# Start-up path of x: sharing the PSUM evacuation and squaring between the Vector and Scalar engines, PE warm-up transposes, and an earlier third start job

A Trainium2 kernel in raw Bass, reviewed for correctness before it was run.

## The reference

~~~python
import math
import jax, jax.numpy as jnp
from jax import lax
import numpy as np
D_MODEL = 1024
BATCH = 1
SEQ = 512
DEPTH = 2
DEC_BATCH = 1
DEC_SEQ = 32
PAST_LEN = 256
CHUNK = 64
HEAD_DIM = 64
H_A = 8
H_B = 4
H_C = 16
D_A = H_A * HEAD_DIM
D_B = H_B * 2 * HEAD_DIM
D_C = H_C * HEAD_DIM
IN_AB = 3 * D_A + 3 * D_B
IN_C = 3 * D_C + H_C
A_LEFT_CHUNKS = 8
A_PAST = A_LEFT_CHUNKS * CHUNK
A_BAND = A_PAST + CHUNK
REL_CLIP = 128
D_FF = 2816
N_SUB = 3
MACARON_W = 0.5
Q_BLOCK = 128
EPS = 1e-6
NEG_INF = -1e30
FORGET_BIAS_INIT = 3.0
ATTN_SCALE = HEAD_DIM ** -0.5
kernel_name = 'hybrid_chunk_stream_encoder_step'
def _rmsnorm(x, g):
    x32 = x.astype(jnp.float32)
    y = x32 * lax.rsqrt(jnp.mean(x32 * x32, axis=-1, keepdims=True) + EPS)
    return (y * g.astype(jnp.float32)).astype(x.dtype)
def _swiglu(h, wg, wu, wd):
    return (jax.nn.silu(h @ wg) * (h @ wu)) @ wd
def _alibi_slopes(n):
    return jnp.asarray([2.0 ** (-8.0 * (i + 1) / n) for i in range(n)], jnp.float32)
def _lambda_init(li):
    return 0.8 - 0.6 * math.exp(-0.3 * li)
def _ada(c, w, b):
    mod = jax.nn.silu(c) @ w + b
    return mod.reshape(c.shape[0], N_SUB, 3, c.shape[-1])
def _sub_in(x, mod, i, g_pre):
    return _rmsnorm(x, g_pre) * (1.0 + mod[:, i, 1][:, None]) + mod[:, i, 0][:, None]
def _sub_out(x, mod, i, g_post, out, res_w):
    return x + res_w * (1.0 + mod[:, i, 2][:, None]) * _rmsnorm(out, g_post)
def _blocks(a):
    b, s = a.shape[:2]
    return jnp.moveaxis(a.reshape((b, s // Q_BLOCK, Q_BLOCK) + a.shape[2:]), 1, 0)
def _unblocks(a):
    a = jnp.moveaxis(a, 0, 1)
    return a.reshape((a.shape[0], a.shape[1] * a.shape[2]) + a.shape[3:])
def _band(a):
    b, s = a.shape[:2]
    nc = s // CHUNK
    ap = jnp.pad(a, ((0, 0), (A_PAST, 0), (0, 0), (0, 0)))
    ac = ap.reshape((b, nc + A_LEFT_CHUNKS, CHUNK) + a.shape[2:])
    return jnp.concatenate([ac[:, j:j + nc] for j in range(A_LEFT_CHUNKS + 1)], axis=2)
def _chunk_relpos_core(q, k, v, q_pos, k_pos, valid, table):
    rel = jnp.clip(q_pos[:, None] - k_pos[None, :], -REL_CLIP, REL_CLIP) + REL_CLIP
    bias = table.astype(jnp.float32)[:, rel]
    s = jnp.einsum('bcqhd,bckhd->bchqk', q, k).astype(jnp.float32) * ATTN_SCALE + bias[None, None]
    s = jnp.where(valid[None, :, None, None, :], s, NEG_INF)
    p = jax.nn.softmax(s, axis=-1).astype(v.dtype)
    return jnp.einsum('bchqk,bckhd->bcqhd', p, v)
def _diff_core(q, k, v, q_pos, k_pos, lam, slopes):
    s = jnp.einsum('bqhid,bkhid->bhiqk', q, k).astype(jnp.float32) * ATTN_SCALE
    dist = jnp.abs(q_pos[:, None] - k_pos[None, :]).astype(jnp.float32)
    s = s - slopes[None, :, None, None, None] * dist[None, None, None]
    vis = (k_pos[None, :] // CHUNK) <= (q_pos[:, None] // CHUNK)
    s = jnp.where(vis, s, NEG_INF)
    p = jax.nn.softmax(s, axis=-1)
    attn = (p[:, :, 0] - lam * p[:, :, 1]).astype(v.dtype)
    return jnp.einsum('bhqk,bkhd->bqhd', attn, v)
def _forget_core(q, k, v, dq, dk, q_pos, k_pos):
    s = jnp.einsum('bqhd,bkhd->bhqk', q, k).astype(jnp.float32) * ATTN_SCALE
    s = s + jnp.swapaxes(dq, 1, 2)[..., :, None] - jnp.swapaxes(dk, 1, 2)[..., None, :]
    s = jnp.where(k_pos[None, :] <= q_pos[:, None], s, NEG_INF)
    p = jax.nn.softmax(s, axis=-1).astype(v.dtype)
    return jnp.einsum('bhqk,bkhd->bqhd', p, v)
def _mixer_ab(h, w_in, w_out, relpos, lam_vec, subln, lam_init, cache):
    bsz, t = h.shape[:2]
    proj = h @ w_in
    qa, ka, va, qb, kb, vb = jnp.split(
        proj, [D_A, 2 * D_A, 3 * D_A, 3 * D_A + D_B, 3 * D_A + 2 * D_B], axis=-1)
    qa = qa.reshape(bsz, t, H_A, HEAD_DIM)
    ka = ka.reshape(bsz, t, H_A, HEAD_DIM)
    va = va.reshape(bsz, t, H_A, HEAD_DIM)
    qb = qb.reshape(bsz, t, H_B, 2, HEAD_DIM)
    kb = kb.reshape(bsz, t, H_B, 2 * HEAD_DIM)
    vb = vb.reshape(bsz, t, H_B, 2 * HEAD_DIM)
    lv = lam_vec.astype(jnp.float32)
    lam = jnp.exp(jnp.sum(lv[0] * lv[1])) - jnp.exp(jnp.sum(lv[2] * lv[3])) + lam_init
    slopes = _alibi_slopes(H_B)
    if cache is None:
        nc = t // CHUNK
        valid = (jnp.arange(nc)[:, None] * CHUNK - A_PAST + jnp.arange(A_BAND)[None, :]) >= 0
        out_a = _chunk_relpos_core(qa.reshape(bsz, nc, CHUNK, H_A, HEAD_DIM), _band(ka), _band(va),
                                   A_PAST + jnp.arange(CHUNK), jnp.arange(A_BAND), valid, relpos)
        pos = jnp.arange(t)
        kb4 = kb.reshape(bsz, t, H_B, 2, HEAD_DIM)
        out_b = _unblocks(lax.map(lambda xs: _diff_core(xs[0], kb4, vb, xs[1], pos, lam, slopes),
                                  (_blocks(qb), pos.reshape(-1, Q_BLOCK))))
        w = min(A_PAST, t)
        new = (ka[:, t - w:], va[:, t - w:], kb, vb)
    else:
        cak, cav, cbk, cbv = cache
        past = cbk.shape[1]
        w = cak.shape[1]
        q_pos = past + jnp.arange(t)
        k_pos_a = jnp.concatenate([past - w + jnp.arange(w), q_pos])
        ka_all = jnp.concatenate([cak, ka], axis=1)[:, None]
        va_all = jnp.concatenate([cav, va], axis=1)[:, None]
        out_a = _chunk_relpos_core(qa[:, None], ka_all, va_all, q_pos, k_pos_a,
                                   jnp.ones((1, w + t), dtype=bool), relpos)
        kb_all = jnp.concatenate([cbk, kb], axis=1).reshape(bsz, past + t, H_B, 2, HEAD_DIM)
        vb_all = jnp.concatenate([cbv, vb], axis=1)
        out_b = _diff_core(qb, kb_all, vb_all, q_pos, jnp.arange(past + t), lam, slopes)
        new = (ka, va, kb, vb)
    out_a = out_a.reshape(bsz, t, D_A)
    out_b = (_rmsnorm(out_b, subln) * (1.0 - lam_init)).reshape(bsz, t, D_B)
    return jnp.concatenate([out_a, out_b], axis=-1) @ w_out, new
def _mixer_c(h, w_in, b_f, w_out, cache):
    bsz, t = h.shape[:2]
    proj = h @ w_in
    q, k, v, fl = jnp.split(proj, [D_C, 2 * D_C, 3 * D_C], axis=-1)
    q = q.reshape(bsz, t, H_C, HEAD_DIM)
    k = k.reshape(bsz, t, H_C, HEAD_DIM)
    v = v.reshape(bsz, t, H_C, HEAD_DIM)
    logf = jax.nn.log_sigmoid(fl.astype(jnp.float32) + b_f.astype(jnp.float32))
    if cache is None:
        dcum = jnp.cumsum(logf, axis=1)
        pos = jnp.arange(t)
        out = _unblocks(lax.map(lambda xs: _forget_core(xs[0], k, v, xs[1], dcum, xs[2], pos),
                                (_blocks(q), _blocks(dcum), pos.reshape(-1, Q_BLOCK))))
    else:
        ck, cv, clf = cache
        past = ck.shape[1]
        dpast = jnp.cumsum(clf.astype(jnp.float32), axis=1)
        dpast = dpast - dpast[:, -1:]
        dq = jnp.cumsum(logf, axis=1)
        out = _forget_core(q, jnp.concatenate([ck, k], axis=1), jnp.concatenate([cv, v], axis=1),
                           dq, jnp.concatenate([dpast, dq], axis=1),
                           past + jnp.arange(t), jnp.arange(past + t))
    return out.reshape(bsz, t, D_C) @ w_out, (k, v, logf)
def setup_inputs(seed: int = 0) -> dict:
    key = jax.random.key(seed)
    ks = jax.random.split(key, 32)
    n_even = (DEPTH + 1) // 2
    n_odd = DEPTH // 2
    a_win = min(A_PAST, PAST_LEN)
    def nrm(k, shape, s):
        return jax.random.normal(k, shape, jnp.float32) * s
    return {
        'x_prompt': nrm(ks[0], (BATCH, SEQ, D_MODEL), 1.0),
        'x_sample': nrm(ks[1], (DEC_BATCH, DEC_SEQ, D_MODEL), 1.0),
        'c_prompt': nrm(ks[2], (BATCH, D_MODEL), 1.0),
        'c_sample': nrm(ks[3], (DEC_BATCH, D_MODEL), 1.0),
        'cache_a_k': nrm(ks[4], (n_even, DEC_BATCH, a_win, H_A, HEAD_DIM), 1.0),
        'cache_a_v': nrm(ks[5], (n_even, DEC_BATCH, a_win, H_A, HEAD_DIM), 1.0),
        'cache_b_k': nrm(ks[6], (n_even, DEC_BATCH, PAST_LEN, H_B, 2 * HEAD_DIM), 1.0),
        'cache_b_v': nrm(ks[7], (n_even, DEC_BATCH, PAST_LEN, H_B, 2 * HEAD_DIM), 1.0),
        'cache_c_k': nrm(ks[8], (n_odd, DEC_BATCH, PAST_LEN, H_C, HEAD_DIM), 1.0),
        'cache_c_v': nrm(ks[9], (n_odd, DEC_BATCH, PAST_LEN, H_C, HEAD_DIM), 1.0),
        'cache_c_logf': jax.nn.log_sigmoid(FORGET_BIAS_INIT + nrm(ks[10], (n_odd, DEC_BATCH, PAST_LEN, H_C), 1.0)),
        'w_ada': nrm(ks[11], (DEPTH, D_MODEL, 3 * N_SUB * D_MODEL), 0.1 * D_MODEL ** -0.5),
        'b_ada': nrm(ks[12], (DEPTH, 3 * N_SUB * D_MODEL), 0.02),
        'norm_pre': 1.0 + nrm(ks[13], (DEPTH, N_SUB, D_MODEL), 0.05),
        'norm_post': 1.0 + nrm(ks[14], (DEPTH, N_SUB, D_MODEL), 0.05),
        'ffn_w_gate': nrm(ks[15], (DEPTH, 2, D_MODEL, D_FF), D_MODEL ** -0.5),
        'ffn_w_up': nrm(ks[16], (DEPTH, 2, D_MODEL, D_FF), D_MODEL ** -0.5),
        'ffn_w_down': nrm(ks[17], (DEPTH, 2, D_FF, D_MODEL), D_FF ** -0.5),
        'w_in_ab': nrm(ks[18], (n_even, D_MODEL, IN_AB), D_MODEL ** -0.5),
        'w_out_ab': nrm(ks[19], (n_even, D_A + D_B, D_MODEL), (D_A + D_B) ** -0.5),
        'relpos_a': nrm(ks[20], (n_even, H_A, 2 * REL_CLIP + 1), 0.2),
        'lambda_b': nrm(ks[21], (n_even, 4, HEAD_DIM), 0.1),
        'subln_b': 1.0 + nrm(ks[22], (n_even, 2 * HEAD_DIM), 0.05),
        'w_in_c': nrm(ks[23], (n_odd, D_MODEL, IN_C), D_MODEL ** -0.5),
        'b_f': FORGET_BIAS_INIT + nrm(ks[24], (n_odd, H_C), 0.5),
        'w_out_c': nrm(ks[25], (n_odd, D_C, D_MODEL), D_C ** -0.5),
    }
def reference(x_prompt, x_sample, c_prompt, c_sample,
              cache_a_k, cache_a_v, cache_b_k, cache_b_v, cache_c_k, cache_c_v, cache_c_logf,
              w_ada, b_ada, norm_pre, norm_post, ffn_w_gate, ffn_w_up, ffn_w_down,
              w_in_ab, w_out_ab, relpos_a, lambda_b, subln_b, w_in_c, b_f, w_out_c):
    def run(x, c, sample):
        a_k, a_v, b_k, b_v, c_k, c_v, c_lf = [], [], [], [], [], [], []
        for li in range(DEPTH):
            mod = _ada(c, w_ada[li], b_ada[li])
            h = _sub_in(x, mod, 0, norm_pre[li, 0])
            x = _sub_out(x, mod, 0, norm_post[li, 0],
                         _swiglu(h, ffn_w_gate[li, 0], ffn_w_up[li, 0], ffn_w_down[li, 0]), MACARON_W)
            h = _sub_in(x, mod, 1, norm_pre[li, 1])
            j = li // 2
            if li % 2 == 0:
                cache = (cache_a_k[j], cache_a_v[j], cache_b_k[j], cache_b_v[j]) if sample else None
                out, new = _mixer_ab(h, w_in_ab[j], w_out_ab[j], relpos_a[j], lambda_b[j], subln_b[j],
                                     _lambda_init(li), cache)
                a_k.append(new[0]); a_v.append(new[1]); b_k.append(new[2]); b_v.append(new[3])
            else:
                cache = (cache_c_k[j], cache_c_v[j], cache_c_logf[j]) if sample else None
                out, new = _mixer_c(h, w_in_c[j], b_f[j], w_out_c[j], cache)
                c_k.append(new[0]); c_v.append(new[1]); c_lf.append(new[2])
            x = _sub_out(x, mod, 1, norm_post[li, 1], out, 1.0)
            h = _sub_in(x, mod, 2, norm_pre[li, 2])
            x = _sub_out(x, mod, 2, norm_post[li, 2],
                         _swiglu(h, ffn_w_gate[li, 1], ffn_w_up[li, 1], ffn_w_down[li, 1]), MACARON_W)
        return (x, jnp.stack(a_k), jnp.stack(a_v), jnp.stack(b_k), jnp.stack(b_v),
                jnp.stack(c_k), jnp.stack(c_v), jnp.stack(c_lf))
    y_prompt, p_a_k, p_a_v, p_b_k, p_b_v, p_c_k, p_c_v, p_c_logf = run(x_prompt, c_prompt, False)
    y_sample, s_a_k, s_a_v, s_b_k, s_b_v, s_c_k, s_c_v, s_c_logf = run(x_sample, c_sample, True)
    return (y_prompt, y_sample,
            p_a_k, p_a_v, p_b_k, p_b_v, p_c_k, p_c_v, p_c_logf,
            s_a_k, s_a_v, s_b_k, s_b_v, s_c_k, s_c_v, s_c_logf)
_drawn_inputs = setup_inputs
def setup_inputs(seed=0):
    import zlib
    import numpy as np
    out = dict(_drawn_inputs(seed))
    spreads = {}
    factors = {'relpos_a': 2.927}
    for name, (base, spread) in spreads.items():
        noise = np.random.default_rng([zlib.crc32(name.encode()), seed]).standard_normal(out[name].shape)
        drawn = base * np.exp(spread * noise) if base else spread * noise
        out[name] = __import__('jax').numpy.asarray(drawn.astype(out[name].dtype))
    for name, factor in factors.items():
        out[name] = (out[name] * factor).astype(out[name].dtype)
    return out
~~~

## The kernel before

This version passed the check below.

Parts that the change does not touch are left out, as marked.

~~~python
from contextlib import ExitStack
import numpy as np
import concourse.bass as bass
from concourse import mybir
F32 = mybir.dt.float32
F32R = mybir.dt.float32r
I32 = mybir.dt.int32
ALU = mybir.AluOpType
ACT = mybir.ActivationFunctionType
AX = mybir.AxisListType
P = 128
DM = 1024
KT = DM // P
SEQ, DEC, PAST = 512, 32, 256
TOK = SEQ + DEC
HALF = TOK // 2
NG = 4
GT = HALF // NG
QT = SEQ // P
D_FF = 2816
FT = D_FF // P
HD = 64
REL = 128
NSUB = 6
EPS = 1e-6
NEG = -1e30
LAM_INIT = 0.2
PSLOTS = 4
NRAW, NREG = 4, 3
KIND = ["ffn", "ab", "ffn", "ffn", "c", "ffn"]
JOB = 512
JOB_U = 4
JB = JOB // P
START = (0, 2, 1, 3)
NJOB = 2 * 9 * DM // JOB
HEAD = 3
OUT_PART = {"ab": {1: ((0, 0),), 2: ((0, 1),), 4: ((0, 2),), 5: ((0, 3),), 7: ((0, 4),), 8: ((0, 5),), 10: ((0, 6),),
                   11: ((1, 0),), 12: ((1, 1),), 13: ((1, 2),), 14: ((1, 3), (1, 4)), 15: ((1, 5), (1, 6))},
            "c": {s: ((s // 7, s % 7),) for s in range(14)}}
OUT_LAST = {"ab": 3, "c": 6}
DCH = ((0, 8), (8, 7), (15, 7))
ONCE = {"ffn": 6, "ab": 2, "c": 2}
POOL_X = [(6, 7)] * 6
APART = {"ffn": (7,), "ab": (6, 7), "c": (6, 7)}
NORM_V = [(0, 1)] * 5 + [(0, 1, 2, 3)]
FL_DECAY = 15
STEPS = 14
LIN_STEPS = 12
SCORE_STEPS = {0: 2, 2: 2, 4: 4, 8: 2}
TURN_STEPS = {"a": (4, 8, 11), "c": (4, 8, 11), "b": (5, 9, 11), None: (4, 8, 11)}
GU_JOBS = {0: {f: 4 + i for i, f in enumerate((4, 6, 8, 10, 12, 14, 16, 18))},
           2: {f: 16 + i for i, f in enumerate((4, 7, 10, 13, 16, 19))},
           3: {f: 25 + i for i, f in enumerate((4, 7, 10, 13, 16, 19))},
           5: {4: 34, 8: 35}}
DN_JOBS = {0: {4 * i: 12 + i for i in range(4)}, 2: {5 * i: 22 + i for i in range(3)},
           3: {5 * i: 31 + i for i in range(3)}, 5: {}}
JOB_ORDER = list(START) + list(range(4, NJOB))
JOB_POS = {n: i for i, n in enumerate(JOB_ORDER)}
ITEMS = 2 * HEAD + FT - HEAD
# ... lines 60 to 66 left out
def down_units():
    return [(m, c) for m in range(KT) for c in range(len(DCH))]
class Plan:
    def __init__(self):
# ... lines 71 to 80 left out
    def load(self, name, tiles, split=True, hl=None, behind=None):
        slot = len(self.order) % NRAW
        self.raw_used[slot] += 1
        u = dict(name=name, tiles=tiles, slot=slot, landed=16 * self.raw_used[slot], prev=self.raw_last[slot],
# ... lines 85 to 178 left out
def program(nc, ins, outs):
# ... lines 180 to 184 left out
    U = ws.units
# ... lines 186 to 196 left out
    rel_rows = nc.dram_tensor("rel_rows", (8, 384), F32, kind="Internal").ap()
    rel_scratch = nc.dram_tensor("rel_scratch", (8, P, 384), F32, kind="Internal").ap()
    dec_scratch = nc.dram_tensor("decay_scratch", (16, SEQ + PAST + DEC), F32, kind="Internal").ap()
# ... lines 200 to 213 left out
    with ExitStack() as ctx:
        def sem(name):
            return ctx.enter_context(nc.semaphore(name))
# ... lines 217 to 351 left out
        lin = ctx.enter_context(nc.psum_tensor("lin", [P, 4, 512], F32))
        ps_s = ctx.enter_context(nc.psum_tensor("ps_s", [P, 2, 512], F32))
        ps_t = ctx.enter_context(nc.psum_tensor("ps_t", [P, 512], F32))
        ps_o = ctx.enter_context(nc.psum_tensor("ps_o", [P, 512], F32))
        def pair(a):
            return lin[:, 2 * a:2 * a + 2, 0:HALF]
        def bank(b):
            return lin[:, b, 0:HALF]
        def half(a):
            return slice(a * HALF, (a + 1) * HALF)
        def groups(a):
            return ((0, slice(0, HALF)),) if a == 0 else ((0, slice(HALF, SEQ)), (1, slice(SEQ, TOK)))
        def two(ap):
            return ap.rearrange("p (a n) -> p a n", a=2)
        def stat(b):
            return ps_s[:, 0, b * GT:(b + 1) * GT]
        def root_bank(j, a, n):
            return ps_s[:, 1, 0:HALF] if n == 1 or (j < 0 and a == 1) else ps_t[:, 0:HALF]
        def start_bank(i):
            return (ps_o, lin[:, 1, :], lin[:, 2, :], lin[:, 3, :])[i]
        def start_rows(i):
            return start_w[:, JOB_U * i, 0, :]
        def start_cols(n):
            return start_bank(JOB_POS[n])[:, 0:2 * JB]
        def job_bank(n):
            return (ps_o, ps_t)[JOB_POS[n] % 2]
        def square_slot(i):
            return two(work[:, i % 2, :])
        def coef_of(n):
            return n // 6, n % 6 // 2, slice(JB * (n % 2), JB * (n % 2) + JB)
        raw_in = [sem(f"raw_in{k}") for k in range(NRAW)]
        start_in = [sem(f"start_in{k}") for k in range(JOB_U * len(START))]
        unit_done = sem("unit_done")
        hi_done = sem("hi_done")
        hi_half = sem("hi_half")
        lo_done = sem("lo_done")
        const_in = sem("const_in")
        x_in = sem("x_in")
        pool_const = sem("pool_const")
        const_tr = sem("const_tr")
        silu_zero = sem("silu_zero")
        silu_c_done = sem("silu_c_done")
        sel4_done = sem("sel4_done")
        rows_ps = sem("rows_ps")
        rows_out = sem("rows_out")
        vec_const = sem("vec_const")
        xt_ps = sem("xt_ps")
        x_copied = sem("x_copied")
        x_squared = sem("x_squared")
        x_summed = sem("x_summed")
        gate_read = sem("gate_read")
        prod_done = sem("prod_done")
        act_hi_done = sem("act_hi_done")
        act_lo_done = sem("act_lo_done")
        y_done = sem("y_done")
        sq_done = sem("sq_done")
        sq_added = sem("sq_added")
        xy_done = sem("xy_done")
        xy_added = sem("xy_added")
        mean_done = sem("mean_done")
        std_done = sem("std_done")
        root_done = sem("root_done")
        spread_done = sem("spread_done")
        rstd_done = sem("rstd_done")
        var_step = sem("var_step")
        var_done = sem("var_done")
        y_norm_p = sem("y_norm_p")
# ... lines 419 to 515 left out
        def stages(emit, kind, after_first=None):
            emit(Stage(kind, 0))
            if after_first is not None:
                after_first()
            for st in range(1, 9):
# ... lines 521 to 525 left out
        def split_next(half_split, st, s):
            if st.new is not None and s >= 0 and s % 4 < 2 and s < 10:
                u = st.unit(s // 4 + 1) if s < 8 else next_unit(st)
                if u is not None:
                    half_split(u, s % 4)
        def tr_plan(st):
            lag = 3 if st.att == "b" else 2
            found = []
            for s in range(STEPS + 2):
                j = s - lag
                if st.att is not None and 0 <= j < 10 and (st.att != "b" or j % 2):
                    found.append((s, "probs"))
                if st.new is not None and s in TURN_STEPS[st.att]:
                    found.append((TURN_STEPS[st.att].index(s), "turn"))
            return found
        def turn_bank(st, i):
            return ps_o if st.st == 0 and i == 1 else ps_t
        def by_vector(n):
            return n % 2 == 0
        def copies_to(n):
            return sum(by_vector(q) == by_vector(n) for q in range(n + 1))
        nat_order = [(a, t) for t in (0, 1) for a in (0, 1)] + [(a, t) for t in (2, 3, QT) for a in (0, 1)]
        def keys(t):
            return (t + 1) * P if t < QT else PAST + DEC
        def rows(t):
            return P if t < QT else DEC
        def score_bank(j, t):
            at = keys(1) if t == 0 else 0
            return ps_s[0:rows(t), j % 2, at:at + keys(t)]
        def last_before(j, m, a):
            return 2 * KT * j + item_order(KIND[j]).index((m, a))
        def item_unit(j, m):
            return ("d", j, m, 2) if KIND[j] == "ffn" else ("o", j, m)
        def out_total(j):
            return 2 * KT * (j + 1)
        def rstd_at(j, a, n):
            return 2 + 4 * j + 2 * a + n if j + 1 < NSUB else 2 + 4 * j + a + n
        def x_adds(j, a, m):
            before = [len(POOL_X[q]) for q in range(j)]
            mine = POOL_X[j]
            p = 2 * sum(before) + a * len(mine) + sum(t <= m for t in mine)
            return p, 2 * KT * j + KT * a + m + 1 - p
        def y_norms(j, a, m):
            v = 2 * sum(len(NORM_V[q]) for q in range(j)) + a * len(NORM_V[j]) + sum(t <= m for t in NORM_V[j])
            return 2 * KT * j + KT * a + m + 1 - v, v
        def adds(j, a, m):
            before = sum(2 * (KT - 1 - len(APART[k])) for k in KIND[:j])
            order = item_order(KIND[j])
            return before + sum(0 < q < APART[KIND[j]][0] for q, _ in order[:order.index((m, a)) + 1])
        def slot_before(j, a, m):
            order = item_order(KIND[j])
# ... lines 577 to 580 left out
        def item_banks(i):
            f, halves = items_gu[i]
            if len(halves) == 2:
                return (0, 1), (2, 3)
            return (i % 2,) * 2, (2 + i % 2,) * 2
        def columns(halves):
            return slice(halves[0] * HALF, (halves[-1] + 1) * HALF)
        def gate_out(i, up):
            f, halves = items_gu[i]
            return pair(int(up)) if len(halves) == 2 else bank(2 * int(up) + i % 2)
        def hidden_work(i):
            f, halves = items_gu[i]
            return two(work[:, f % 2, :]) if len(halves) == 2 else work[:, f % 2, half(halves[0])]
        @block.sync
        def _(sp):
            def slot_free(u):
                if u["prev"] is None:
                    return
                prev = U[u["prev"]]
                if prev["acc"] is not None:
                    sp.wait_ge(acc_step, prev["acc"])
                else:
# ... lines 603 to 681 left out
        def _(pool):
            nc.gpsimd.memset(silu_pad[:], 0.0).then_inc(silu_zero, 1)
            nc.gpsimd.memset(ident[:], 0.0).then_inc(pool_const, 1)
            nc.gpsimd.memset(mean_w[:], 1.0 / DM).then_inc(pool_const, 1)
            nc.gpsimd.memset(causal[:], 0.0).then_inc(pool_const, 1)
# ... lines 687 to 814 left out
        def _(pe):
# ... lines 816 to 829 left out
            def chunk(name, halves, out, hi, lo, k0=0, first=True, last=True, gradual=None, mid=None):
# ... lines 831 to 834 left out
                for k in range(u["tiles"]):
                    if gradual is not None:
                        pe.wait_ge(h_lo_done, gradual + k + 1)
                    if mid is not None and k in mid:
                        mid[k]()
                    for n, (w, mv) in enumerate(((w_h, hi), (w_h, lo), (w_l, hi))):
# ... lines 841 to 849 left out
                if a == 0:
                    for u in units:
                        pe.wait_ge(lo_done, u["idx"] + 1)
                for k in range(KT):
                    pe.wait_ge(h_lo_done, gradual + k + 1)
                    if k in mid:
                        mid[k]()
                    for name, u, out in zip(names, units, outs):
                        w_h, w_l = slot_hi[u["hl"]], slot_lo[u["hl"]]
                        for n, (w, mv) in enumerate(((w_h, h_hi), (w_h, h_lo), (w_l, h_hi))):
                            m = nc.tensor.matmul(out, w_tile(w, k), mv[:, k, half(a)],
                                                 start=k == 0 and n == 0, stop=k == KT - 1 and n == 2)
                        if k == KT - 1:
                            m.then_inc(unit_done, 1)
                            steps[0] += 1
                            assert ws.count[name, a] == steps[0], (name, a, steps[0])
            def first_rows(i):
                if i == 1:
                    pe.wait_ge(x_copied, KT)
                bank_i = start_bank(i)
                for k in range(JOB_U):
                    pe.wait_ge(start_in[JOB_U * i + k], 16)
                    for t in range(2):
                        kt = 2 * k + t
                        g = kt % 4
                        w = start_w[:, JOB_U * i + k, t, :]
                        if kt == 0:
                            nc.tensor.matmul(bank_i[:, :], silu_first, w, start=True, stop=True)
                        else:
                            m = nc.tensor.matmul(bank_i[32 * g:32 * g + 32, :], silu_w[:, kt, :], w,
                                                 start=False, stop=True, skip_group_check=True)
                m.then_inc(rows_ps, 1)
            def first_cols(i):
                pe.wait_ge(rows_out, i + 1)
                out = start_cols(START[i])
                for b in range(JB):
                    m = nc.tensor.matmul(out[:, 2 * b:2 * b + 2], start_rows(i)[:, b * P:(b + 1) * P], sel4[:],
                                         start=True, stop=True)
                m.then_inc(job_summed, 1)
            def turn_job(n, j):
                pe.wait_ge(acc_folded, JOB_POS[n] + 1 - len(START))
                pe.wait_ge(job_coef, JOB_POS[n] - 1)
                pe.wait_ge(pre_done, 2 * KT * (j + 1))
                out = job_bank(n)
                for b in range(JB):
                    m = nc.tensor.transpose(out[:, b * P:(b + 1) * P], acc[:, 0, b * P:(b + 1) * P], ident[:])
                m.then_inc(job_summed, 1)
            def group_sums(j, a, b):
                parts = [sums[:, a, b, :]]
                for t in APART[KIND[j]]:
                    n = last_before(j, t, a)
                    parts.append(xy[:, half(n % 2)] if b == 2 else square_slot(n - 2 * KT * j)[:, b, :])
                for g in range(NG):
                    out, c = stat(b)[32 * g:32 * g + 32, :], slice(g * GT, (g + 1) * GT)
                    for i, part in enumerate(parts):
                        m = nc.tensor.matmul(out, mean_w[:, 0:32], part[:, c], start=i == 0, stop=i == len(parts) - 1)
                return m
            def mean(j, a):
# ... lines 908 to 918 left out
            def spread(j, a, n):
# ... lines 920 to 925 left out
                for g in range(NG):
                    m = nc.tensor.matmul(root_bank(j, a, n)[:, g * GT:(g + 1) * GT],
                                         ident[:, 32 * g:32 * g + 1].broadcast_to([P, P]), root[:, a, n - 1, :],
                                         start=True, stop=True)
                m.then_inc(spread_done, 1)
# ... lines 931 to 934 left out
            def head_bank(j, kind, a, i, name):
                if kind == "ffn":
# ... lines 937 to 944 left out
                    elif up:
                        pe.wait_ge(job_coef, len(START))
                    return bank(b)
                k = name[3] if name[0] == "q" else None
# ... lines 949 to 972 left out
            def gate_up(j):
                base = ITEMS * ffn_index(j)
                sums_at = {f + 2: n for f, n in GU_JOBS[j].items()}
                for i in range(2 * HEAD, ITEMS):
                    f = items_gu[i][0]
                    for up, name in enumerate((("g", j, f), ("u", j, f))):
                        pe.wait_ge(prod_done if up else gate_read, base + i)
                        chunk(name, (0, 1), {a: lin[:, item_banks(i)[up][a], 0:HALF] for a in (0, 1)}, h_hi, h_lo)
                        if not up and f in sums_at:
                            turn_job(sums_at[f], j)
            def project(j, kind):
# ... lines 984 to 986 left out
                for part, group in enumerate(groups_of):
                    for i, (name, halves) in enumerate(group):
# ... lines 989 to 1000 left out
                        if kind == "ffn" and m == 0:
                            pe.wait_ge(act_lo_done, base + HEAD + sum(DCH[c]))
                        out = {a: bank(2 * (m % 2) + a) for a in halves}
                        src = (act_hi, act_lo) if kind == "ffn" else (o_hi, o_lo)
                        mid = None
                        if part == 2:
                            mid = {1: {3: lambda: spread(j, 0, 1)}}
                            if j + 1 < NSUB:
                                mid[2] = {3 if kind == "ffn" else 2: lambda: spread(j, 0, 2)}
                            mid = mid.get(i)
                        chunk(name, halves, out, *src, k0=DCH[c][0] if kind == "ffn" else 0, first=c == 0,
                              last=kind != "ffn" or c == len(DCH) - 1, mid=mid)
                        if part == 0 and i in sums_behind:
                            turn_job(sums_behind[i], j)
                        if part == 2 and i == 0:
                            mean(j, 0)
            pe.wait_ge(pool_const, 11)
            pe.wait_ge(const_in, 16 * 6)
            nc.tensor.transpose(ps_s[:, 0, 0:16], c_rows[:], ident[0:16, 0:16])
            nc.tensor.transpose(ps_s[:, 0, 16:112], norm_rows[:], ident[0:96, 0:96]).then_inc(const_tr, 1)
            nc.tensor.transpose(ps_s[:, 1, 0:72], ada_rows[:, 0, :], ident[0:72, 0:72])
            nc.tensor.transpose(ps_s[:, 1, 72:144], ada_rows[:, 1, :], ident[0:72, 0:72]).then_inc(const_tr, 1)
            pe.wait_ge(x_in, 32)
            for m in range(KT):
                if m >= 2:
                    pe.wait_ge(x_copied, m - 1)
                for t in range(QT):
                    nc.tensor.transpose(lin[:, 2 * (m % 2), t * P:(t + 1) * P], x_nat[:, t, m * P:(m + 1) * P], ident[:])
                nc.tensor.transpose(lin[:, 2 * (m % 2) + 1, 0:DEC], x_nat[0:DEC, QT, m * P:(m + 1) * P],
                                    ident[0:DEC, 0:DEC]).then_inc(xt_ps, 1)
            pe.wait_ge(silu_c_done, 2)
            first_rows(0)
            first_rows(1)
            pe.wait_ge(vec_const, 2)
            pe.wait_ge(x_summed, KT - 1)
            for a in (0, 1):
                for g in range(NG):
                    m = nc.tensor.matmul(stat(a)[32 * g:32 * g + 32, :], mean_w[:, 0:32],
                                         sums[:, a, 0, g * GT:(g + 1) * GT], start=True, stop=True)
                m.then_inc(mean_done, 1)
            pe.wait_ge(sel4_done, 1)
            first_cols(0)
            first_cols(1)
            for a in (0, 1):
                spread(-1, a, 2)
            first_rows(2)
            first_rows(3)
            first_cols(2)
            first_cols(3)
            def stage(st):
                order = st.order
                att = st.att
                evs = st.ev()
                lag = 3 if att == "b" else 2
                def lin_chunk(s, part_half):
                    k, part = divmod(s, 4)
                    u = st.unit(k)
                    out = (0, 1, 0)[k]
                    if part == 0 and part_half == 0:
                        pe.wait_ge(lo_done, u["idx"] + 1)
                        pe.wait_ge(kv_evac, evs + (0, 0 if st.st == 1 else -1, 1)[k])
                    kt = 2 * part + part_half
                    w_h, w_l = slot_hi[u["hl"]], slot_lo[u["hl"]]
                    for n, (w, mv) in enumerate(((w_h, h_hi), (w_h, h_lo), (w_l, h_hi))):
                        for a in range(2):
                            m = nc.tensor.matmul(lin[:, 2 * out + a, 0:HALF], w[:, kt, :], mv[:, kt, half(a)],
                                                 start=kt == 0 and n == 0, stop=kt == KT - 1 and n == 2)
                    if kt == KT - 1:
# ... lines 1069 to 1071 left out
                def turn(i):
# ... lines 1073 to 1081 left out
                    n = tr_plan(st).index((i, "turn"))
                    if turn_bank(st, i) is ps_t:
                        wait_tr(base + (1 if st.st == 0 and i == 2 else n))
                    if i < 2:
                        for t in range(QT):
                            m = nc.tensor.transpose(turn_bank(st, i)[:, t * P:(t + 1) * P], src[:, t * P:(t + 1) * P],
                                                    ident[:])
                    else:
                        pe.wait_ge(cache_k[new], 16 * (st.same_new + 1))
                        nc.tensor.transpose(ps_t[0:DEC, 0:P], kT[:, new, SEQ:TOK], ident[:])
                        nc.tensor.transpose(ps_t[0:DEC, P:2 * P], vT[:, SEQ:TOK], ident[:])
                        for c in range(2):
                            m = nc.tensor.transpose(ps_t[:, (2 + c) * P:(3 + c) * P], ck_nat[:, new, c, :], ident[:])
                    m.then_inc(tr_ps, 1)
                def wait_tr(n):
# ... lines 1097 to 1186 left out
                def turn_normed(hd, out, out_dec):
# ... lines 1188 to 1194 left out
                    m.then_inc(ot_ps, 1)
                    nc.tensor.transpose(out_dec, b_nat[0:DEC, hd, QT, :], ident[0:DEC, 0:DEC]).then_inc(ot_ps, 1)
                if st.st == 0:
                    head(st.j, st.kind)
# ... lines 1199 to 1278 left out
        def _(act):
            def split(name):
# ... lines 1281 to 1286 left out
                dst = slot_hi[u["hl"]]
                nc.scalar.activation(w_all(dst, u["tiles"]), raw_all(u, dst), ACT.Copy).then_inc(hi_done, 1)
            def half_split(u, part):
                if part == 0:
# ... lines 1291 to 1323 left out
            def std_out(j, a):
                act.wait_ge(mean_done, 2 + 2 * j + a + 1)
                if a == 0 and KIND[j] == "ffn":
                    act.wait_ge(job_summed, len(jobs_by(j)))
                nc.scalar.activation(root[:, a, 0, :], stat(0), ACT.Sqrt, bias=eps[:, 0:1]).then_inc(std_done, 1)
            def jobs_by(j):
# ... lines 1330 to 1334 left out
            def rstd_out(j, a):
                act.wait_ge(spread_done, rstd_at(j, a, 1))
                nc.scalar.activation(rstd[:, a, :], root_bank(j, a, 1), ACT.Copy).then_inc(rstd_done, 1)
            def hidden(j, a, tiles):
                for m in tiles:
# ... lines 1340 to 1425 left out
            def head_first():
# ... lines 1427 to 1429 left out
                split(("g", 0, 1))
                act.wait_ge(job_summed, len(START))
                split(("u", 0, 1))
                gate(0, 0)
# ... lines 1434 to 1488 left out
            def project_ffn(j):
                names = [("d", j, m, c) for m, c in down_units()]
                load_table(2 * j + 1, ACT.Sqrt)
                for i, (m, c) in enumerate(down_units()):
                    if i + 1 < len(names):
                        split(names[i + 1])
                    if c == 2 and m < 6:
                        take(j, m, 0)
                        take(j, m, 1)
                tail_ffn(j)
            act.wait_ge(const_tr, 1)
            nc.scalar.activation(silu_c[:].rearrange("p k g -> p g k"),
                                 ps_s[:, 0, 0:16].rearrange("p (g k) -> p g k", g=2), ACT.Silu).then_inc(silu_c_done, 1)
            act.wait_ge(silu_zero, 1)
            nc.scalar.activation(silu_w[:, :, 0:2].rearrange("p k g -> p g k"),
                                 ps_s[:, 0, 0:16].rearrange("p (g k) -> p g k", g=2), ACT.Silu)
            nc.scalar.activation(silu_first[:, 0:2], ps_s[:, 0, 0:16:KT], ACT.Silu).then_inc(silu_c_done, 1)
            act.wait_ge(pool_const, 9)
            for m in range(KT):
                act.wait_ge(x_copied, m + 1)
                if m >= 3:
                    act.wait_ge(x_summed, m - 2)
                nc.scalar.activation(sums[:, :, 0, :] if m == 0 else two(work[:, m % 2, :]), two(x[:, m, :]),
                                     ACT.Square).then_inc(x_squared, 1)
            def rows_of(i):
                act.wait_ge(rows_ps, i + 1)
                nc.scalar.activation(start_rows(i), start_bank(i)[:, :], ACT.Copy).then_inc(rows_out, 1)
            act.wait_ge(lam_done, 2)
            nc.scalar.activation(lam[:, 2:4], lam[:, 0:2], ACT.Exp).then_inc(lam_done, 1)
            rows_of(0)
            rows_of(1)
            for a in (0, 1):
                act.wait_ge(var_done, a + 1)
                nc.scalar.activation(root[:, a, 1, :], mean_c[:, a, :], ACT.Sqrt, bias=eps[:, 0:1]).then_inc(std_done, 1)
            hidden(0, 0, range(0, 4))
            split(("g", 0, 0))
            rows_of(2)
            rows_of(3)
            def first_stage(st, evac, empty_turn):
                j = st.j
                for k in range(3):
                    evac(k, 0)
                hidden(j, 1, range(KT))
                if st.kind == "c":
                    forget_act()
                for k in range(3):
                    evac(k, 1)
                split(("q", j, 1, 0))
                for i in range(3):
                    empty_turn(i)
            def forget_act():
                act.wait_ge(fl_done, 3)
                nc.scalar.activation(e_t[:], e_t[:], ACT.Exp).then_inc(fl_act, 1)
                act.wait_ge(fl_done, 4)
                nc.scalar.activation(l_t[:], u_t[:], ACT.Ln).then_inc(fl_act, 1)
            def stage(st):
                order, att = st.order, st.att
                plan_t = tr_plan(st)
                def evac(k, a=None):
# ... lines 1548 to 1550 left out
                    src = pair((0, 1, 0)[k]) if a is None else bank((0, 2, 3)[k])
                    nc.scalar.activation(two(dst) if a is None else dst[:, half(a)], src, ACT.Copy,
                                         scale=HD ** -0.5 if k == 2 else 1.0).then_inc(kv_evac, 1)
                def empty_turn(i):
                    n = plan_t.index((i, "turn"))
                    act.wait_ge(tr_ps, st.at("tr") + n + 1)
                    if i < 2:
                        if i == 0:
                            act.wait_ge(kv_stored[st.new], 64 * st.same_new)
                        dst = (v_nat if i else k_nat)[:, st.new, 0:QT, :].rearrange("p t n -> p (t n)")
                        nc.scalar.activation(dst, turn_bank(st, i)[:, :], ACT.Copy).then_inc(tr_out, 1)
                    else:
                        nc.scalar.activation(k_nat[0:DEC, st.new, QT, :], ps_t[0:DEC, 0:P], ACT.Copy)
                        nc.scalar.activation(v_nat[0:DEC, st.new, QT, :], ps_t[0:DEC, P:2 * P], ACT.Copy)
                        nc.scalar.activation(ckT[:, st.new, :], ps_t[:, 2 * P:4 * P], ACT.Copy).then_inc(tr_out, 1)
                def empty_probs(j, q, lag):
                    t = order[j][0]
# ... lines 1568 to 1571 left out
                    if t < QT:
                        nc.scalar.activation(dst[:, 0:t + 1, :].rearrange("p b n -> p (b n)"),
                                             ps_t[:, 0:(t + 1) * P], ACT.Copy).then_inc(tr_out, 1)
                    else:
                        nc.scalar.activation(dst[:, 0:2, 0:DEC],
                                             ps_t[:, 0:2 * P].rearrange("p (b n) -> p b n", b=2)[:, :, 0:DEC], ACT.Copy)
                        nc.scalar.activation(dst[0:DEC, 2, 0:DEC], ps_t[0:DEC, 2 * P:2 * P + DEC], ACT.Copy)\
                            .then_inc(tr_out, 1)
                def exps(j):
# ... lines 1581 to 1649 left out
            def normed_hi(hd, src, src_dec):
                act.wait_ge(ot_ps, 2 * hd + 1)
                nc.scalar.activation(o_hi[:, 4 + hd, 0:SEQ], src, ACT.Copy).then_inc(o_hi_done, 1)
                act.wait_ge(ot_ps, 2 * hd + 2)
                nc.scalar.activation(o_hi[:, 4 + hd, SEQ:TOK], src_dec, ACT.Copy).then_inc(o_hi_done, 1)
            def empty_forget():
                for n, (dst, k) in enumerate(((lf_nat, 0), (dqT, 1))):
                    act.wait_ge(fl_ps, 2 + n)
                    nc.scalar.activation(dst[:, 0:QT, :], ps_s[:, k, 0:64].rearrange("p (t h) -> p t h", h=16),
                                         ACT.Copy).then_inc(fl_act, 1)
                    nc.scalar.activation(dst[0:DEC, QT, :], ps_s[0:DEC, k, 64:80], ACT.Copy).then_inc(fl_act, 1)
            for j, kind in enumerate(KIND):
                if kind == "ffn":
# ... lines 1663 to 1676 left out
        def _(dve):
# ... lines 1678 to 1964 left out
            def gate_up(j):
                head_ffn(j)
                jobs = {2 * f: n for f, n in GU_JOBS[j].items()}
                for i in range(2 * HEAD, ITEMS):
# ... lines 1969 to 1971 left out
                    p = piece_at(jobs, 2 * f)
                    if p is not None:
                        accumulate(*p)
                    split(("g", j, f + 1) if f + 1 < FT else ("d", j, 0, 0))
                    p = piece_at(jobs, 2 * f + 1)
                    if p is not None:
                        accumulate(*p)
                    product(j, i)
# ... lines 1980 to 1982 left out
            def project_ffn(j):
                names = [("d", j, m, c) for m, c in down_units()]
                held = None
                for i, (m, c) in enumerate(down_units()):
                    if i + 1 < len(names):
                        split(names[i + 1])
                    if held is not None:
                        add_squares(j, held, 0)
                        add_squares(j, held, 1)
                        held = None
                    p = piece_at(DN_JOBS[j], i)
                    if p is not None:
                        accumulate(*p)
                    if c == 2 and 0 < m < 6:
                        if p is not None and p[1] == JOB_U - 1:
                            held = m
                            continue
                        add_squares(j, m, 0)
                        add_squares(j, m, 1)
                    if i - 5 in DN_JOBS[j]:
                        coefs(DN_JOBS[j][i - 5])
                tail_ffn(j)
            def project_mixer(j):
                add_squares(j, 1, 0)
                split(("o", j, 4))
                add_squares(j, 1, 1)
                split(("o", j, 5))
                tail_mixer(j)
            dve.wait_ge(silu_c_done, 2)
            nc.vector.tensor_copy(norms[:].rearrange("p a s k -> p (a s k)"), ps_s[:, 0, 16:112]).then_inc(vec_const, 1)
            dve.wait_ge(const_tr, 2)
            nc.vector.tensor_copy(ada_b[:].rearrange("p l f -> p (l f)"), ps_s[:, 1, 0:144]).then_inc(vec_const, 1)
            dve.wait_ge(pool_const, 11)
            nc.vector.tensor_reduce(sel4[:], ident[:].rearrange("p (g c) -> p c g", c=32)[:, 0:2, :], AX.X, ALU.add)\
                .then_inc(sel4_done, 1)
            dve.wait_ge(vec_const, 2)
            for m in range(KT + 1):
                if m < KT:
                    dve.wait_ge(xt_ps, m + 1)
                    nc.vector.tensor_copy(x[:, m, 0:SEQ], lin[:, 2 * (m % 2), :])
                    nc.vector.tensor_copy(x[:, m, SEQ:TOK], lin[:, 2 * (m % 2) + 1, 0:DEC]).then_inc(x_copied, 1)
                if m > 1:
                    dve.wait_ge(x_squared, m)
                    if m > 2:
                        dve.wait_ge(x_summed, m - 2)
                    nc.vector.tensor_tensor(sums[:, :, 0, :], sums[:, :, 0, :], two(work[:, (m - 1) % 2, :]), ALU.add)\
                        .then_inc(x_summed, 1)
            dve.wait_ge(lam_landed, 32)
            lam_p = xy[:, 0:2 * HD].rearrange("p (a d) -> p a d", a=2)
            nc.vector.tensor_tensor(lam_p, lam_in[:, 0:4:2, :], lam_in[:, 1:4:2, :], ALU.mult).then_inc(lam_done, 1)
            dve.wait_ge(lam_done, 1)
            nc.vector.tensor_reduce(lam[:, 0:2], lam_p, AX.X, ALU.add).then_inc(lam_done, 1)
            dve.wait_ge(mean_done, 2)
            for a in (0, 1):
                nc.vector.tensor_copy(mean_c[:, a, :], stat(a)).then_inc(var_done, 1)
            dve.wait_ge(lam_done, 3)
            step(nc.vector.tensor_tensor(lam[:, 4:5], lam[:, 3:4], lam[:, 2:3], ALU.subtract))
            step(nc.vector.tensor_scalar(lam[:, 7:8], lam[:, 4:5], -LAM_INIT, None, ALU.add))
            step(nc.vector.tensor_scalar(sub_g[:], sub_g[:], 1.0 - LAM_INIT, None, ALU.mult))
            dve.wait_ge(rel_dram, 16)
            nc.vector.tensor_copy(rel_rev[:, P - 1:3 * P], rel_in[:, ::-1]).then_inc(rel_done, 1)
            nc.vector.tensor_copy(rel_rev[:, 0:P - 1], rel_in[:, 2 * REL:2 * REL + 1].broadcast_to([8, P - 1]))\
                .then_inc(rel_done, 1)
            for a in (0, 1):
                invert(a + 1, a, 1)
            coefs(0)
            coefs(2)
            inputs(0, 0, range(0, 4))
            split(("g", 0, 0))
            coefs(1)
            coefs(3)
            inputs(0, 0, range(4, KT + 1))
            split(("u", 0, 0))
            split(("g", 0, 1))
            def second_half(j):
                low(j, 1, 0)
                for m in range(2, KT):
                    renew(j, 1, m)
                    scale(j, 1, m)
                    low(j, 1, m - 1)
                low(j, 1, KT - 1)
            def first_stage(st):
                j = st.j
                if st.kind == "c":
                    forget_gate()
                else:
# ... lines 2069 to 2260 left out
_INS = ["x_prompt", "x_sample", "c_prompt", "c_sample", "cache_a_k", "cache_a_v", "cache_b_k", "cache_b_v",
# ... lines 2262 to 2264 left out
_OUTS = [(1, SEQ, DM), (1, DEC, DM),
# ... lines 2266 to 2269 left out
def kernel(**inputs):
# ... lines 2271 to 2274 left out
    for name in _INS:
        a = np.ascontiguousarray(inputs[name])
        arrays[f"in_{name}"] = a
        ins.append(nc.dram_tensor(f"in_{name}", a.shape, mybir.dt.from_np(a.dtype), kind="ExternalInput").ap())
    outs = [nc.dram_tensor(f"out_{i}", shape, F32, kind="ExternalOutput").ap() for i, shape in enumerate(_OUTS)]
# ... lines 2280 to 2283 left out
~~~

## The change

The change shortens the prologue. The Scalar engine copies tiles 2, 4 and 6 of the transposed input out of PSUM, and it squares every tile straight from PSUM instead of waiting for the SBUF copy. The Vector engine copies the other tiles with one 544-column instruction each. 48 dummy transposes keep the PE busy while x loads, and the third start job's row matmuls and evacuation move ahead of the first spread and the first hidden tiles.

~~~diff
--- before.py
+++ after.py
@@ -31,8 +31,10 @@
 JOB = 512
 JOB_U = 4
 JB = JOB // P
 START = (0, 2, 1, 3)
+X_ACT = (2, 4, 6)
+WARM = 48
 NJOB = 2 * 9 * DM // JOB
 HEAD = 3
 OUT_PART = {"ab": {1: ((0, 0),), 2: ((0, 1),), 4: ((0, 2),), 5: ((0, 3),), 7: ((0, 4),), 8: ((0, 5),), 10: ((0, 6),),
                    11: ((1, 0),), 12: ((1, 1),), 13: ((1, 2),), 14: ((1, 3), (1, 4)), 15: ((1, 5), (1, 6))},
@@ -396,8 +398,9 @@
         rows_out = sem("rows_out")
         vec_const = sem("vec_const")
         xt_ps = sem("xt_ps")
         x_copied = sem("x_copied")
+        x_copied_a = sem("x_copied_a")
         x_squared = sem("x_squared")
         x_summed = sem("x_summed")
         gate_read = sem("gate_read")
         prod_done = sem("prod_done")
@@ -544,8 +547,13 @@
             return n % 2 == 0
         def copies_to(n):
             return sum(by_vector(q) == by_vector(n) for q in range(n + 1))
         nat_order = [(a, t) for t in (0, 1) for a in (0, 1)] + [(a, t) for t in (2, 3, QT) for a in (0, 1)]
+        def turned_x0(m):
+            return lin[:, 2 * (m % 2):2 * (m % 2) + 2, :].rearrange("p a n -> p (a n)")[:, 0:TOK]
+        def x_copy(m):
+            by_act = sum(q in X_ACT for q in range(m + 1))
+            return (x_copied_a, by_act) if m in X_ACT else (x_copied, m + 1 - by_act)
         def keys(t):
             return (t + 1) * P if t < QT else PAST + DEC
         def rows(t):
             return P if t < QT else DEC
@@ -864,9 +872,10 @@
                             steps[0] += 1
                             assert ws.count[name, a] == steps[0], (name, a, steps[0])
             def first_rows(i):
                 if i == 1:
-                    pe.wait_ge(x_copied, KT)
+                    pe.wait_ge(*x_copy(KT - 1))
+                    pe.wait_ge(x_squared, KT)
                 bank_i = start_bank(i)
                 for k in range(JOB_U):
                     pe.wait_ge(start_in[JOB_U * i + k], 16)
                     for t in range(2):
@@ -1019,12 +1028,15 @@
             nc.tensor.transpose(ps_s[:, 0, 0:16], c_rows[:], ident[0:16, 0:16])
             nc.tensor.transpose(ps_s[:, 0, 16:112], norm_rows[:], ident[0:96, 0:96]).then_inc(const_tr, 1)
             nc.tensor.transpose(ps_s[:, 1, 0:72], ada_rows[:, 0, :], ident[0:72, 0:72])
             nc.tensor.transpose(ps_s[:, 1, 72:144], ada_rows[:, 1, :], ident[0:72, 0:72]).then_inc(const_tr, 1)
+            for _ in range(WARM):
+                nc.tensor.transpose(ps_t[:, 0:P], ident[:], ident[:])
             pe.wait_ge(x_in, 32)
             for m in range(KT):
                 if m >= 2:
-                    pe.wait_ge(x_copied, m - 1)
+                    pe.wait_ge(*x_copy(m - 2))
+                    pe.wait_ge(x_squared, m - 1)
                 for t in range(QT):
                     nc.tensor.transpose(lin[:, 2 * (m % 2), t * P:(t + 1) * P], x_nat[:, t, m * P:(m + 1) * P], ident[:])
                 nc.tensor.transpose(lin[:, 2 * (m % 2) + 1, 0:DEC], x_nat[0:DEC, QT, m * P:(m + 1) * P],
                                     ident[0:DEC, 0:DEC]).then_inc(xt_ps, 1)
@@ -1040,11 +1052,11 @@
                 m.then_inc(mean_done, 1)
             pe.wait_ge(sel4_done, 1)
             first_cols(0)
             first_cols(1)
+            first_rows(2)
             for a in (0, 1):
                 spread(-1, a, 2)
-            first_rows(2)
             first_rows(3)
             first_cols(2)
             first_cols(3)
             def stage(st):
@@ -1504,12 +1516,14 @@
                                  ps_s[:, 0, 0:16].rearrange("p (g k) -> p g k", g=2), ACT.Silu)
             nc.scalar.activation(silu_first[:, 0:2], ps_s[:, 0, 0:16:KT], ACT.Silu).then_inc(silu_c_done, 1)
             act.wait_ge(pool_const, 9)
             for m in range(KT):
-                act.wait_ge(x_copied, m + 1)
+                act.wait_ge(xt_ps, m + 1)
+                if m in X_ACT:
+                    nc.scalar.activation(x[:, m, :], turned_x0(m), ACT.Copy).then_inc(x_copied_a, 1)
                 if m >= 3:
                     act.wait_ge(x_summed, m - 2)
-                nc.scalar.activation(sums[:, :, 0, :] if m == 0 else two(work[:, m % 2, :]), two(x[:, m, :]),
+                nc.scalar.activation(sums[:, :, 0, :] if m == 0 else two(work[:, m % 2, :]), two(turned_x0(m)),
                                      ACT.Square).then_inc(x_squared, 1)
             def rows_of(i):
                 act.wait_ge(rows_ps, i + 1)
                 nc.scalar.activation(start_rows(i), start_bank(i)[:, :], ACT.Copy).then_inc(rows_out, 1)
@@ -1519,11 +1533,11 @@
             rows_of(1)
             for a in (0, 1):
                 act.wait_ge(var_done, a + 1)
                 nc.scalar.activation(root[:, a, 1, :], mean_c[:, a, :], ACT.Sqrt, bias=eps[:, 0:1]).then_inc(std_done, 1)
+            rows_of(2)
             hidden(0, 0, range(0, 4))
             split(("g", 0, 0))
-            rows_of(2)
             rows_of(3)
             def first_stage(st, evac, empty_turn):
                 j = st.j
                 for k in range(3):
@@ -2016,12 +2030,11 @@
             nc.vector.tensor_reduce(sel4[:], ident[:].rearrange("p (g c) -> p c g", c=32)[:, 0:2, :], AX.X, ALU.add)\
                 .then_inc(sel4_done, 1)
             dve.wait_ge(vec_const, 2)
             for m in range(KT + 1):
-                if m < KT:
+                if m < KT and m not in X_ACT:
                     dve.wait_ge(xt_ps, m + 1)
-                    nc.vector.tensor_copy(x[:, m, 0:SEQ], lin[:, 2 * (m % 2), :])
-                    nc.vector.tensor_copy(x[:, m, SEQ:TOK], lin[:, 2 * (m % 2) + 1, 0:DEC]).then_inc(x_copied, 1)
+                    nc.vector.tensor_copy(x[:, m, :], turned_x0(m)).then_inc(x_copied, 1)
                 if m > 1:
                     dve.wait_ge(x_squared, m)
                     if m > 2:
                         dve.wait_ge(x_summed, m - 2)
@@ -2046,8 +2059,9 @@
             for a in (0, 1):
                 invert(a + 1, a, 1)
             coefs(0)
             coefs(2)
+            dve.wait_ge(x_copied_a, len(X_ACT))
             inputs(0, 0, range(0, 4))
             split(("g", 0, 0))
             coefs(1)
             coefs(3)
~~~

## The check

The check is the build for the chip, then a run in the instruction-level simulator with its race detector on. The run must end, and the outputs must be finite and agree with the reference within bounds. The ways it can end:

A. it passes
B. a data race: two accesses to the same memory (SBUF, PSUM or DRAM) that nothing orders, a PSUM bank conflict among them
C. a semaphore race: a wait that different increments can meet, or an increment or clear that is not ordered with a wait and can change what the wait sees
D. deadlock or hang: instructions wait on each other for ever, whether the build finds the cycle, the simulator stops, or the run times out
E. NaN or inf turns up in an output or on the way
F. wrong values: finite, but they differ from the reference by more than the check allows
G. a read of memory that was never written or still holds another tile's data, or an access out of bounds
H. the build refuses the kernel: no space, an operand or instruction that the hardware rules do not allow, or a check of the builder such as low-precision accumulation
I. the chip stops the program with an error

## The review, before the run

**Least trusted: the two readers of `lin` in the x loop.** Tile m is turned into banks `2*(m%2)` and `2*(m%2)+1`, and `xt_ps` rises to m+1.

- For m = 0, 1, 3, 5, 7 the Vector engine waits `dve.wait_ge(xt_ps, m + 1)` and runs `tensor_copy(x[:, m, :], turned_x0(m))`.
- The Scalar engine waits `act.wait_ge(xt_ps, m + 1)` and runs `Square` on `two(turned_x0(m))`.

Both wait for the same increment, and then both read the same two banks on all 128 partitions. At m = 0 the copy and the square read banks 0 and 1, and no semaphore lies between them in either direction. The old `act.wait_ge(x_copied, m + 1)` ordered them, and its square read SBUF. The new `x_copied_a` only concerns tiles where one engine does both reads.

The bytes are only read, so no value is at stake by ordinary hazard rules. PSUM is stricter. The Trainium skill ("PSUM — Partial Sum Buffer") says that two engines in one bank and quadrant at once collide, Scalar reads against Vector reads included, and that readers can get wrong data.

The untouched code appears to respect this:

- The norms copy from `ps_s[:, 0, 16:112]` waits `silu_c_done` 2, although its data only needs `const_tr` 1. That keeps it behind the Scalar reads of `ps_s[:, 0, 0:16]`.
- The first `Sqrt` reads `mean_c` in SBUF rather than `stat(a)` beside the Vector copy.

What stays open is whether the detector reports a pair of reads.

**Bank reuse by the PE: safe.** `x_copy` gives (x_copied,1), (x_copied,2), (x_copied_a,1), (x_copied,3), (x_copied_a,2), (x_copied,4), (x_copied_a,3), (x_copied,5) for m = 0..7. The real increments are five and three. Tile m waits for `x_copy(m - 2)` and `x_squared >= m - 1`, so both readers of m-2 are done. `first_rows(1)` waits for `x_copied` 5 and `x_squared` 8, which frees all four banks, also for `first_rows(2)` and `first_rows(3)`.

**Square and sum counts: safe.** There are eight `x_squared` and seven `x_summed` increments. Square m reuses `work[:, m % 2, :]` after `x_summed >= m - 2`, which is when square m-2 was added. No cycle: Scalar tile 3 needs sum 1, which needs only squares 0 and 1. PE tile 4 needs only Scalar work on tile 2.

**Readers of x: safe in the shown code.** Vector reads wait `x_copied_a` 3 before `inputs(0, 0, ...)`. The Vector engine's own copies reach that point through `x_copied` 5 on the PE and then `mean_done` 2. A left-out wait on `x_copied` above 5 would hang, but every wait shown has been converted.

**Shape and initialised bytes: safe.** `turned_x0(m)` covers 512 columns of one bank and 32 of the next, all written by the five transposes. The second half of `two(...)` spans columns 272 to 543 and crosses the bank line. The Trainium skill ("Advanced Engine Details and Errata") allows one instruction to read several banks.

**Warm-up: safe.** `ident` is ready after `pool_const` 11. `ps_t[:, 0:P]` has no reader until `spread(-1, 0, 2)` overwrites it with `start=True`, later on the same engine.

**Moved start job: safe.** `first_cols(0)` and `first_cols(1)` need `rows_out` 1 and 2, both produced before `rows_of(2)`. `first_rows(2)` needs only its four loads. `rows_of(2)` waits `rows_ps` 3, and nothing before that on the PE waits for `hidden`. `first_cols(2)` and `first_cols(3)` still meet `rows_out` 3 and 4 in order.

**Numerics:** the same fp32 values are squared, in the same summing order.

Chances: A 0.33, B 0.58, C 0.01, D 0.03, E 0.005, F 0.015, G 0.01, H 0.015, I 0.005.

Forecast: B.

## The result

The version failed with a data race.

~~~text
PsumBankConflict: PSUM bank conflict (core 0): Activation READ(lin) and the earlier DVE READ(lin) both use PSUM bank 0, partitions 0-31, and nothing orders them: the earlier instruction is DVE instruction #4 and engine Activation is only synchronized with DVE instructions through #0. Two engines may not access one 2048-byte PSUM bank within the same 32-partition quadrant at the same time, reads included and whether or not their bytes overlap (here partitions 0-127 on DVE and 0-127 on Activation): the bank is one single-ported RAM per partition and the hardware does not arbitrate. On trn2 the NEFF runs to completion and NRT reports TRAINIUM_NC_ERROR_TYPE_PSUM_COLLISION (NRT_EXEC_COMPLETED_WITH_ERR, code 1004), a colliding read can return corrupted data and a colliding Activation or DVE write is mostly dropped; measured for every pairing of a PE write, an Activation read or write and a DVE read or write in one block, clean across quadrants and across banks. Order the two with a semaphore wait, or put them on different banks. (neuron-cc's scheduler fences such pairs, in a pass concourse does not run; Tile serializes the accesses to each PSUM bank.)
Prior Instruction I-25593 : DVE TensorCopy wait:S[xt_ps]>=1 out=[dt.float32@x_52_set:[[4352, 128], [1, 544]]] in=[dt.float32@lin_set:[[2048, 128], [1, 544]]]  update:S[x_copied]++1
Current Instruction I-21691 : ACT Activation wait:S[xt_ps]>=1 out=[dt.float32@sums_59_set:[[1632, 128], [816, 2], [1, 272]]] in=[dt.float32@lin_set:[[2048, 128], [1, 544]], 0, 1, 0] func=ActivationFunctionType.Square  update:S[x_squared]++1
~~~

## The repair

A later version passed the same check. Against the failing version:

~~~diff
--- before.py
+++ after.py
@@ -1511,25 +1511,26 @@
             act.wait_ge(const_tr, 1)
             nc.scalar.activation(silu_c[:].rearrange("p k g -> p g k"),
                                  ps_s[:, 0, 0:16].rearrange("p (g k) -> p g k", g=2), ACT.Silu).then_inc(silu_c_done, 1)
             act.wait_ge(silu_zero, 1)
             nc.scalar.activation(silu_w[:, :, 0:2].rearrange("p k g -> p g k"),
                                  ps_s[:, 0, 0:16].rearrange("p (g k) -> p g k", g=2), ACT.Silu)
             nc.scalar.activation(silu_first[:, 0:2], ps_s[:, 0, 0:16:KT], ACT.Silu).then_inc(silu_c_done, 1)
             act.wait_ge(pool_const, 9)
             for m in range(KT):
-                act.wait_ge(xt_ps, m + 1)
                 if m in X_ACT:
+                    act.wait_ge(xt_ps, m + 1)
                     nc.scalar.activation(x[:, m, :], turned_x0(m), ACT.Copy).then_inc(x_copied_a, 1)
+                else:
+                    act.wait_ge(*x_copy(m))
                 if m >= 3:
                     act.wait_ge(x_summed, m - 2)
-                nc.scalar.activation(sums[:, :, 0, :] if m == 0 else two(work[:, m % 2, :]), two(turned_x0(m)),
-                                     ACT.Square).then_inc(x_squared, 1)
+                nc.scalar.activation(sums[:, :, 0, :] if m == 0 else two(work[:, m % 2, :]), two(turned_x0(m) if m in X_ACT else x[:, m, :]), ACT.Square).then_inc(x_squared, 1)
             def rows_of(i):
                 act.wait_ge(rows_ps, i + 1)
                 nc.scalar.activation(start_rows(i), start_bank(i)[:, :], ACT.Copy).then_inc(rows_out, 1)
             act.wait_ge(lam_done, 2)
             nc.scalar.activation(lam[:, 2:4], lam[:, 0:2], ACT.Exp).then_inc(lam_done, 1)
             rows_of(0)
             rows_of(1)
             for a in (0, 1):
                 act.wait_ge(var_done, a + 1)
~~~

## Why

The x loop lets two engines read one pair of PSUM banks, and both are released by the same increment. For a tile outside `X_ACT`, the Vector engine runs `dve.wait_ge(xt_ps, m + 1)` and then `nc.vector.tensor_copy(x[:, m, :], turned_x0(m)).then_inc(x_copied, 1)`. The Scalar engine runs `act.wait_ge(xt_ps, m + 1)` and then a `Square` of `two(turned_x0(m))`. `turned_x0(m)` is columns 0 to 543 of the pair that starts at `lin` bank `2 * (m % 2)`. Nothing there orders the copy and the square: for m >= 3 the Scalar engine also waits for `x_summed` m - 2, but the Vector engine raises that before it copies tile m.

The message is the trip m = 0. Both instructions show `wait:S[xt_ps]>=1`, which is m + 1 = 1. The Activation writes `sums_59`, and the Scalar loop writes `sums` only in the case `if m == 0`. Both inputs are `lin_set:[[2048, 128], [1, 544]]`, on partitions 0-127. The one increment of `xt_ps` frees both. By the message, the Scalar engine is synchronized with Vector instructions only through #0, and the copy is #4. The checker therefore finds two unordered reads of bank 0.

Before the change this pair could not arise. The Scalar engine waited `act.wait_ge(x_copied, m + 1)` and squared `two(x[:, m, :])`, which is in SBUF. The change removed both the wait and the SBUF source for every tile, although the Scalar engine does its own copy only for tiles 2, 4 and 6. By the code, tiles 1, 3, 5 and 7 have the same pair of readers. The run stopped at the first conflict and does not show them.

The repair branches on `X_ACT`. For other tiles it waits `act.wait_ge(*x_copy(m))`, which gives `x_copied` values 1, 2, 3, 4, 5 for m = 0, 1, 3, 5, 7. It then squares `x[:, m, :]`. The first part orders the square after the Vector copy, and the second takes its read out of PSUM. The SBUF read also needs the wait, because the copy must have written `x` first. Keeping the PSUM source and adding only the wait should also order the two reads; that was not run.

For tiles 2, 4 and 6 the copy and the square stay on the Scalar engine, one after the other, and read PSUM as before. Moving `act.wait_ge(xt_ps, m + 1)` into that branch loses nothing, since the Vector engine has waited for `xt_ps` before it raises `x_copied`.

This is a cure, not a way of quieting the checker: the overlapping access is gone. On the Scalar side, bank pair 2 and 3 is no longer read in this loop. Bank pair 0 and 1 passes from the Vector engine at tile 0 to the Scalar engine at tile 2 through the PE, which waits `pe.wait_ge(*x_copy(m - 2))` before refilling it.

The repair leaves the 48 warm-up transposes, the Vector engine's two-bank copies, `x_copied_a` and the earlier third start job as they were, and the later version passed. None of these needed mending. The PE's `pe.wait_ge(x_squared, m - 1)` is also untouched. It is still needed for the tiles squared from PSUM and only conservative for the rest.

The evidence does not settle how much of the intended time gain remains.

## On a chip

Yes, it can do harm there: the Trainium skill ("PSUM — Partial Sum Buffer") says a Scalar read and a Vector read in one bank and quadrant at once raise the collision error and that colliding readers mostly get wrong data, and the tool message says that a colliding read can return corrupted data. Both instructions start from one semaphore increment, so overlap is likely, but no chip run of this kernel is shown.

## The review in hindsight

The review was right, and it named the exact pair. The deciding step was to set the two waits side by side: "Both wait for the same increment, and then both read the same two banks on all 128 partitions." It then noted that the removed `act.wait_ge(x_copied, m + 1)` had ordered them, and that `x_copied_a` helps only tiles where one engine does both reads.

It did not dismiss the pair as harmless reads, and applied the bank-and-quadrant rule instead. The support from untouched code was sound: the norms copy waits for `silu_c_done` 2, later than its data needs.

It left open "whether the detector reports a pair of reads" and kept 0.33 on a pass. Nothing in the kernel code could settle that point; the tool message does, with "reads included". The places it closed as safe, such as the bank reuse by the PE, the two-bank view and the moved start job, were left unchanged by the repair and passed.

## What to carry to other kernels

When a change moves a consumer from an SBUF copy to the PSUM source of that copy, list every engine that now touches the bank and find the semaphore between each two of them, reads against reads included. Two readers on different engines released by one producer's increment are not ordered with each other by it. The unit that counts is the 2 KiB bank and the 32-partition quadrant, so neither read-only use nor disjoint columns make it safe. Check that one engine does all the reads of a bank's contents or that the second engine waits for the first to complete, and that the next write to the bank waits for every reader.
